# A change to a kernel

A Trainium2 kernel in raw Bass. Each change is traced through the code before it is run; then its result is given, and at the end why.

## The inputs

From the reference program:

~~~python
D_MODEL = 1024
BATCH = 1
SEQ = 512
DEPTH = 1
GDN_HEADS = 8
GDN_HEAD_DIM = 128
GDN_WIDTH = GDN_HEADS * GDN_HEAD_DIM
GDN_CONV = 4
GDN_CHUNK = 64
SC_WIDTH = D_MODEL
SC_CONV = 3
N_EXPERTS = 32
TOP_K = 4
D_FF = D_MODEL
SWIGLU_LIMIT = 7.0
SWIGLU_ALPHA = 1.702
MOE_BLOCK = 128
NORM_EPS = 1e-6
IN_SPLITS = (3 * GDN_WIDTH, GDN_WIDTH, GDN_HEADS, GDN_HEADS, SC_WIDTH, SC_WIDTH, SC_WIDTH, D_MODEL, D_MODEL)
D_IN = 4 * GDN_WIDTH + 2 * GDN_HEADS + 3 * SC_WIDTH + 2 * D_MODEL
kernel_name = 'hybrid_gdn_shortconv_moe_block'
_drawn_inputs = setup_inputs
def setup_inputs(seed: int = 0) -> dict:
    key = jax.random.key(seed)
    ks = jax.random.split(key, 20)
    f32 = jnp.float32
    L = DEPTH
    def nrm(k, shape, fan_in):
        return jax.random.normal(k, shape, f32) * (fan_in ** -0.5)
    def gain(k, shape):
        return 1.0 + 0.02 * jax.random.normal(k, shape, f32)
    def small(k, shape):
        return 0.01 * jax.random.normal(k, shape, f32)
    dt = jnp.exp(jax.random.uniform(ks[6], (L, GDN_HEADS), f32, math.log(1e-3), math.log(1e-1)))
    return {
        'x': jax.random.normal(ks[0], (BATCH, SEQ, D_MODEL), f32),
        'norm_mix_g': gain(ks[1], (L, D_MODEL)),
        'w_in': nrm(ks[2], (L, D_MODEL, D_IN), D_MODEL),
        'gdn_conv_w': nrm(ks[3], (L, GDN_CONV, 3 * GDN_WIDTH), GDN_CONV),
        'gdn_A_log': jnp.log(jax.random.uniform(ks[4], (L, GDN_HEADS), f32, 1.0, 16.0)),
        'gdn_dt_bias': dt + jnp.log(-jnp.expm1(-dt)),
        'gdn_norm_g': gain(ks[5], (L, GDN_HEAD_DIM)),
        'w_o_gdn': nrm(ks[7], (L, GDN_WIDTH, D_MODEL), GDN_WIDTH),
        'sconv_w': nrm(ks[8], (L, SC_CONV, SC_WIDTH), SC_CONV),
        'w_o_sconv': nrm(ks[9], (L, SC_WIDTH, D_MODEL), SC_WIDTH),
        'w_mix_out': nrm(ks[10], (L, D_MODEL, D_MODEL), D_MODEL),
        'norm_ffn_g': gain(ks[11], (L, D_MODEL)),
        'w_router': nrm(ks[12], (L, D_MODEL, N_EXPERTS), D_MODEL),
        'b_router': small(ks[13], (L, N_EXPERTS)),
        'w_gate_up': nrm(ks[14], (L, N_EXPERTS, D_MODEL, 2 * D_FF), D_MODEL),
        'b_gate_up': small(ks[15], (L, N_EXPERTS, 2 * D_FF)),
        'w_down': nrm(ks[16], (L, N_EXPERTS, D_FF, D_MODEL), D_FF),
        'b_down': small(ks[17], (L, N_EXPERTS, D_MODEL)),
        'norm_final_g': gain(ks[18], (D_MODEL,)),
    }
def setup_inputs(seed=0):
    import zlib
    import numpy as np
    out = dict(_drawn_inputs(seed))
    spreads = {}
    factors = {'b_gate_up': 8.0, 'b_down': 8.0, 'norm_final_g': 2.911}
    for name, (base, spread) in spreads.items():
        noise = np.random.default_rng([zlib.crc32(name.encode()), seed]).standard_normal(out[name].shape)
        drawn = base * np.exp(spread * noise) if base else spread * noise
        out[name] = __import__('jax').numpy.asarray(drawn.astype(out[name].dtype))
    for name, factor in factors.items():
        out[name] = (out[name] * factor).astype(out[name].dtype)
    return out
~~~

## The kernel

This version passes the check below. Parts that the changes do not touch are left out, as marked.

~~~python
from contextlib import ExitStack
import concourse.bass as bass
from concourse import mybir
ALU = mybir.AluOpType
ACT = mybir.ActivationFunctionType
AX = mybir.AxisListType.X
F32 = mybir.dt.float32
F32R = mybir.dt.float32r
I32 = mybir.dt.int32
U32 = mybir.dt.uint32
P = 128
SPLIT_PASSES = 3
def wait(eng, sem, value):
    if not isinstance(value, int) or value > 0:
        eng.wait_ge(sem, value)
def col(ap):
    return ap.rearrange("(n a) -> n a", a=1)
def hybrid_block(nc, x, norm_mix_g, w_in, gdn_conv_w, gdn_A_log, gdn_dt_bias, gdn_norm_g, w_o_gdn,
                 sconv_w, w_o_sconv, w_mix_out, norm_ffn_g, w_router, b_router, w_gate_up,
                 b_gate_up, w_down, b_down, norm_final_g, out):
    _, SEQ, D = x.shape
    TT = SEQ // P
    KD = D // P
    HEADS = gdn_A_log.shape[1]
# ... lines 25 to 27 left out
    E = w_router.shape[2]
    TOPK = 4
    EPS = 1e-6
    GW = 512
    GT = GW // P
# ... lines 33 to 41 left out
    BLK = 32
    QB = P // BLK
# ... lines 44 to 48 left out
    ub_d = nc.dram_tensor("inverses_scratch", (TT * HEADS * QB, BLK * BLK), F32, kind="Internal").ap()
    with ExitStack() as ctx:
        def sem(name):
            return ctx.enter_context(nc.semaphore(name))
        mixer_sems = []
        def mixer_sem(name):
            mixer_sems.append(nc.alloc_semaphore(name=name))
            return mixer_sems[-1]
        def keep(name, shape, dt=F32):
            return ctx.enter_context(nc.sbuf_tensor(name, shape, dt))
        ident = keep("ident", [P, P])
        tri = keep("tri", [P, P])
# ... lines 61 to 81 left out
        def mix_sb(name, shape, dt=F32):
            return mixer.enter_context(nc.sbuf_tensor(name, shape, dt))
# ... lines 84 to 87 left out
        def front_sb(name, shape, dt=F32):
            return front.enter_context(nc.sbuf_tensor(name, shape, dt))
        qkvT = front_sb("qkvT", [P, QKV, SEQ])
        p1 = ExitStack()
        def p1_sb(name, shape, dt=F32):
            return p1.enter_context(nc.sbuf_tensor(name, shape, dt))
# ... lines 94 to 146 left out
        with nc.Block() as block:
            @block.sync
            def _(sp):
                n = 0
                for src, rows in ((gdn_conv_w[0].rearrange("j (c p) -> (j c) p", p=P), CONV * QKV),
                                  (sconv_w[0].rearrange("j (c p) -> (j c) p", p=P), SCONV * KD),
                                  (norm_mix_g[0].rearrange("(c p) -> c p", p=P), KD)):
                    sp.dma_start(small_rows[n:n + rows, :], src).then_inc(s_rows, 16)
# ... lines 155 to 157 left out
                def load(g, column):
                    for kq in range(2):
                        wait(sp, s_l, 2 * g + kq - 1)
# ... lines 161 to 178 left out
            def _(pool):
# ... lines 180 to 183 left out
                nc.gpsimd.affine_select(out=ident[:], in_=ident[:], compare_op=ALU.not_equal, fill=1.0, base=0,
                                        pattern=[[-1, P]], channel_multiplier=1).then_inc(s_k, 1)
                nc.gpsimd.affine_select(out=tri[:], in_=tri[:], compare_op=ALU.is_ge, fill=0.0, base=0,
                                        pattern=[[1, P]], channel_multiplier=-1).then_inc(s_k, 1)
                nc.gpsimd.affine_select(out=strict[:], in_=strict[:], compare_op=ALU.is_gt, fill=0.0, base=0,
                                        pattern=[[1, P]], channel_multiplier=-1).then_inc(s_k, 1)
                for lv, n in enumerate(PAIRS):
                    block_of = level_mask[:, lv, :].rearrange("p (b r) -> p b r", r=n)
                    nc.gpsimd.affine_select(out=block_of, in_=block_of, compare_op=ALU.is_ge, fill=0.0, base=0,
                                            pattern=[[-n, P // n], [0, n]], channel_multiplier=1).then_inc(s_k, 1)
                    pool.wait_ge(s_k, 8 + 2 * lv)
                    nc.gpsimd.affine_select(out=block_of, in_=block_of, compare_op=ALU.is_ge, fill=0.0, base=n - 1,
                                            pattern=[[n, P // n], [0, n]], channel_multiplier=-1).then_inc(s_k, 1)
                pool.wait_ge(s_k, 7 + 2 * len(PAIRS))
                nc.gpsimd.tensor_tensor(pair_mask[:], level_mask[:, 1:3, :], level_mask[:, 0:2, :],
                                        ALU.subtract).then_inc(s_k, 1)
            @block.scalar
            def _(act):
# ... lines 202 to 212 left out
                def turned(tiles):
                    for k in tiles:
                        act.wait_ge(s_xT, k + 1)
                        nc.scalar.activation(xT_hi[:, k, :], PS[:, k, :], ACT.Copy, scale=mix_gain(k)).then_inc(s_xh, 1)
                def split(g, parts=range(2)):
                    for kq in parts:
                        act.wait_ge(s_raw[kq], 16 * (g + 1))
                        wait(act, s_grp if kq else s_used, g)
                        nc.scalar.activation(hi[:, kq, :, :], raw[:, kq, :, :], ACT.Copy).then_inc(s_h, 1)
# ... lines 222 to 225 left out
                nc.scalar.activation(wab_hi[:], wab_raw[:], ACT.Copy).then_inc(s_abh, 1)
# ... lines 227 to 240 left out
                nc.scalar.activation(ab[:, :], PS[:, 0, :], ACT.Copy).then_inc(s_ab, 1)
# ... lines 242 to 244 left out
                nc.scalar.activation(decay_rate[0:HEADS, :], decay_rate[0:HEADS, :], ACT.Exp).then_inc(s_dact, 1)
                act.wait_ge(s_dvec, 3)
                nc.scalar.activation(sp_e, sp_n, ACT.Exp).then_inc(s_dact, 1)
# ... lines 248 to 278 left out
            def _(dve):
                steps = [0]
                def link(ins):
                    steps[0] = steps[0] + 1
                    ins.then_inc(s_v, 1)
# ... lines 284 to 299 left out
                def turned(tiles):
                    for k in tiles:
                        dve.wait_ge(s_xh, k + 1)
                        nc.vector.scalar_tensor_tensor(out=xT_lo[:, k, :], in0=PS[:, k, :], scalar=mix_gain(k),
                                                       in1=xT_hi[:, k, :].bitcast(F32), op0=ALU.mult,
                                                       op1=ALU.subtract).then_inc(s_xl, 1)
                def split(g, parts=range(2)):
                    for kq in parts:
                        dve.wait_ge(s_h, 2 * g + kq + 1)
                        nc.vector.tensor_tensor(lo[:, kq, :, :], raw[:, kq, :, :], hi[:, kq, :, :].bitcast(F32),
                                                ALU.subtract).then_inc(s_l, 1)
# ... lines 311 to 314 left out
                nc.vector.tensor_tensor(wab_lo[:], wab_raw[:], wab_hi[:].bitcast(F32), ALU.subtract).then_inc(s_abl, 1)
# ... lines 316 to 349 left out
                def conv(q, s, groups_before):
                    for j in range(GT):
# ... lines 352 to 355 left out
                        for d in range(1, CONV):
                            if d > 1:
                                dve.wait_ge(s_v, first + d - 1)
                            ins = nc.vector.scalar_tensor_tensor(
                                out=a[:, d:], in0=src[:, :SEQ - d], scalar=tap_of(CONV - 1 - d, tile),
                                in1=a[:, d:], op0=ALU.mult, op1=ALU.add)
                            ins.then_inc(s_v if d < CONV - 1 else s_bank[s], 1)
# ... lines 363 to 372 left out
            def _(pe):
# ... lines 374 to 400 left out
                for g in range(FLAT):
                    wait(pe, s_bank[g % 2], GT * (g // 2))
# ... lines 403 to 429 left out
        p1.close()
        HS = HEADS // 2
        BOTH = range(2)
        CHUNKS = range(TT)
        LAST = TT - 1
        TH = TT * HEADS
        p2 = ExitStack()
        def p2_sb(name, shape, dt=F32):
# ... lines 438 to 445 stand in the diff
            return qkvT[:, 0:HEADS, c * P:(c + 1) * P]
        def of_k(c):
            return qkvT[:, HEADS:2 * HEADS, c * P:(c + 1) * P]
        def of_v(c):
            return qkvT[:, 2 * HEADS:3 * HEADS, c * P:(c + 1) * P]
        def half(tile, g):
            return tile[:, HS * g:HS * (g + 1), :]
        def toks(by, c, g):
            return by[:, c * HEADS + HS * g:c * HEADS + HS * (g + 1)]
        def wide(small):
            return small.unsqueeze(2).to_broadcast([P, small.shape[1], P])
        def each(mask):
            return mask.unsqueeze(1).to_broadcast([P, HS, P])
        def blocks_of(scratch, c):
            return scratch.rearrange("(c h b) (j i) -> c b j h i", c=TT, b=QB, i=BLK)[c]
        def column_source(weights, first):
            return weights.rearrange("(k p) c -> p k c", p=P)[:, :, first:first + GW]
        SOURCES = [column_source(w_in_d, GA0), column_source(w_in_d, GBB0),
                   column_source(w_in_d, GA0 + GW), column_source(w_in_d, GBB0 + GW)]
        for weights in (w_o_gdn[0], w_o_sconv[0], w_mix_out[0]):
            SOURCES += [column_source(weights, 0), column_source(weights, GW)]
        raw3 = qkvT[:, 0:2 * GT, :].rearrange("p (q k) c -> p q k c", q=2)
        t_raw = [sem(f"s_raw3_loaded{k}") for k in range(2)]
        Z_SOURCES = [column_source(w_in_d, Z0), column_source(w_in_d, Z0 + GW)]
        p2_psum = ExitStack()
        PB = p2_psum.enter_context(nc.psum_tensor("PB", [P, 8, HS, P], F32))
# ... lines 472 to 478 stand in the diff
        wprod = pa_sb("wprod", [P, (BLK // 2) * (BLK // 2)])
        row_sb = pa_sb("row_sb", [TH, 2, P])
        all_ones = pa_sb("all_ones", [P, P])
        sq_k = zT[:].rearrange("p a b -> p (a b)").rearrange("p (t h d) -> p t h d", t=TT, h=HEADS)
        s_tokT, s_tok, s_ones = mixer_sem("s_gates_turned"), mixer_sem("s_gates_by_token"), mixer_sem("s_ones_half")
        s_gp, s_gc, s_grow = mixer_sem("s_gcum_products"), mixer_sem("s_gcum_copied"), mixer_sem("s_gcum_rows")
        s_gout, s_gin = mixer_sem("s_gcum_rows_out"), [mixer_sem(f"s_gcum_rows_in{c}") for c in CHUNKS]
        s_bout, s_bin = mixer_sem("s_beta_rows_out"), [mixer_sem(f"s_beta_rows_in{c}") for c in CHUNKS]
        s_tk, s_sqk, s_kraw, s_redk = (mixer_sem("s_k_turned"), mixer_sem("s_k_squared"), mixer_sem("s_k_by_token"),
                                       mixer_sem("s_k_summed"))
# ... lines 489 to 498 stand in the diff
                                    mixer_sem("s_inverses_out"))
        s_solved = mixer_sem("s_blocks_solved")
        with nc.Block() as block:
# ... lines 502 to 516 stand in the diff
                for c in CHUNKS:
                    sp.dma_start(aqkT[:, c, :, :].rearrange("p h t -> p (h t)"), grow_d[c].partition_broadcast(P)
                                 ).then_inc(s_gin[c], 16)
                sp.wait_ge(s_brs, 1)
                sp.dma_start(brow_d.rearrange("c (h t) -> (c h) t", t=P), row_sb[:, 1, :]).then_inc(s_bout, 16)
                sp.wait_ge(s_bout, 16)
# ... lines 523 to 552 stand in the diff
            @block.scalar
            def _(act):
                def squares(c):
                    for g in BOTH:
                        act.wait_ge(s_tk, 2 * c + g + 1)
                        nc.scalar.activation(half(sq_k[:, c], g), PB[:, 2 * (c % 2) + g], ACT.Square).then_inc(s_sqk, 1)
                def by_token(c):
# ... lines 560 to 572 stand in the diff
                    for j in range(GT):
                        nc.scalar.activation(zT[:, GT * zg + j, :], PB[:, 4 + j].rearrange("p h d -> p (h d)"), ACT.Silu
                                             ).then_inc(z_bank, 1)
                squares(0)
                by_token(0)
                squares(1)
                by_token(1)
                squares(2)
# ... lines 581 to 595 stand in the diff
                z_out(1)
            @block.vector
            def _(dve):
                steps = [0]
                def link(ins):
                    steps[0] += 1
                    ins.then_inc(s_solve, 1)
                    dve.wait_ge(s_solve, steps[0])
                def sums(c):
# ... lines 605 to 619 stand in the diff
                        dve.wait_ge(s_GA, 2 * c + g + 1)
                        dve.wait_ge(s_decL, 2 * c + g + 1)
                        both = PB[:, 2 * g:2 * g + 2].rearrange("p b (x w) d -> p (b x) w d", w=2)
                        nc.vector.tensor_tensor(half(LT[:, c], g), both[:, :, 1, :], half(LT[:, c], g),
                                                ALU.mult).then_inc(s_LT, 1)
                        nc.vector.tensor_tensor(half(aqkT[:, c], g), both[:, :, 0, :], half(aqkT[:, c], g),
                                                ALU.mult).then_inc(s_AT, 1)
                dve.wait_ge(s_tokT, 1)
                turned = PB[:, 7].rearrange("p t c -> p t c")
                nc.vector.tensor_copy(gtok.rearrange("p (t h) -> p t h", t=TT), turned[:, :, 0:HEADS]).then_inc(s_tok, 1)
                nc.vector.tensor_copy(btok.rearrange("p (t h) -> p t h", t=TT), turned[:, :, 32:32 + HEADS]).then_inc(s_tok, 1)
                sums(0)
# ... lines 632 to 637 stand in the diff
                for c in range(1, TT):
                    sums(c)
                dve.wait_ge(s_redk, 2 * TT)
                nc.vector.tensor_scalar(ssk, ssk, EPS, None, ALU.add).then_inc(s_redk, 1)
                dve.wait_ge(s_redk, 2 * TT + 1)
                nc.vector.reciprocal(inv, ssk).then_inc(s_inv, 1)
                dve.wait_ge(s_inv, 1)
# ... lines 645 to 664 stand in the diff
                                               op1=ALU.mult).then_inc(s_brk, 1)
                dve.wait_ge(s_W, 16)
                link(nc.vector.memset(W[:].rearrange("p j i -> p (j i)")[:, 0:BLK * BLK:BLK + 1], 1.0))
                for k in range(1, BLK - 1):
                    n = BLK - 1 - k
# ... lines 670 to 673 left out
                    if k == 10:
                        z_low(1, 1)
                        dve.wait_ge(s_rk, 1)
                        nc.vector.tensor_tensor(brk, btok, rk, ALU.mult).then_inc(s_brk, 1)
                dve.sem_inc(s_solved, 1)
            @block.tensor
            def _(pe):
                for t in CHUNKS:
                    mm = pe.transpose(PB[:, 7, t, :], ab[:, t * P:(t + 1) * P], ident[:, :])
                mm.then_inc(s_tokT, 1)
                def turn_k(c):
                    for g in BOTH:
# ... lines 686 to 688 left out
                        for h in range(HS):
                            mm = pe.transpose(PB[:, 2 * (c % 2) + g, h, :], of_k(c)[:, HS * g + h, :], ident[:, :])
                        mm.then_inc(s_tk, 1)
                def products(c):
                    for g in BOTH:
                        if c == 0:
                            pe.wait_ge(s_sqk, 2 * LAST if g == 0 else 2 * TT)
                            pe.wait_ge(s_kraw, 2 * LAST)
                            pe.wait_ge(s_brs, 1)
                        else:
                            pe.wait_ge(s_AT, 2 * (c - 1) + g + 1)
                        for h in range(HS):
                            n = HS * g + h
                            mm = pe.matmul(PB[:, 2 * g + h // 2, 2 * (h % 2):2 * (h % 2) + 2, :], of_k(c)[:, n, :],
                                           qkvT[:, n:n + HEADS + 1:HEADS, c * P:(c + 1) * P], start=True, stop=True)
                        mm.then_inc(s_GA, 1)
                def z(zg, ks):
                    for k in ks:
                        kq, kk = k // GT, k % GT
                        if kk == 0:
# ... lines 709 to 715 stand in the diff
                        for j in range(GT):
                            w_hi, w_lo = zhi[:, kq, kk, j * P:(j + 1) * P], zlo[:, kq, kk, j * P:(j + 1) * P]
                            dst = PB[:, 4 + j].rearrange("p h d -> p (h d)")
# ... lines 719 to 729 left out
                pe.matmul(PB[0:TH, 7, 1, :], gtok, tri[:, :], start=True, stop=True)
                pe.matmul(PB[:, 7, 0, 0:TH], tri[:, :], gtok, start=True, stop=True)
                pe.matmul(PB[:, 7, 0, TH:2 * TH], all_ones[:, :], gtok, start=True, stop=True).then_inc(s_gp, 1)
# ... lines 733 to 737 left out
                pe.transpose(PB[0:TH, 0, 0, :], brow, ident[:, :]).then_inc(s_browT, 1)
                products(0)
                z(0, (0, 1))
                products(1)
                z(0, (2,))
                products(2)
                z(0, (3,))
                products(3)
                z(0, (4, 5, 6, 7))
                z(1, range(KD))
        pa.close()
# ... lines 749 to 755 stand in the diff
        state = pb_sb("state", [P, HEADS, P])
        r = pb_sb("r", [P, HEADS, P])
        o = pb_sb("o", [P, 2, HEADS, P])
        sq_o = pb_sb("sq_o", [P, HEADS, P])
        vb = pb_sb("vb", [P, HEADS, P])
        vnew = pb_sb("vnew", [P, HEADS, P])
# ... lines 762 to 768 stand in the diff
        s_UT, s_T, s_Yp, s_Y, s_PT, s_U = (mixer_sem("s_U_turned"), mixer_sem("s_T"), mixer_sem("s_Y_product"),
                                           mixer_sem("s_Y"), mixer_sem("s_PT_product"), mixer_sem("s_U"))
        s_kS, s_r1, s_r, s_qS, s_oS = (mixer_sem("s_k_state"), mixer_sem("s_r_part"), mixer_sem("s_r"),
                                       mixer_sem("s_q_state"), mixer_sem("s_o_state"))
        s_vn, s_vnew, s_oa, s_o = mixer_sem("s_v_new_product"), mixer_sem("s_v_new"), mixer_sem("s_o_product"), mixer_sem("s_o")
# ... lines 774 to 778 left out
            return 4 * c + 2 * lv + g
        def carried(c, g):
            return 2 * (c - 1) + g
# ... lines 782 to 788 stand in the diff
                        sp.dma_start(U[rows, c % 2, :, rows], blocks_of(ub_d, c)[b]).then_inc(s_uin[c % 2], 16)
                sp.wait_ge(s_qS, 2 * LAST)
                for kq in range(2):
                    sp.dma_start(raw3[:, kq, :, :], SOURCES[0][:, kq * GT:(kq + 1) * GT, :]).then_inc(t_raw[kq], 16)
            @block.gpsimd
            def _(pool):
                def masks(c):
                    for lv in PAIR:
                        for g in BOTH:
                            if c >= 1:
                                pool.wait_ge(s_Yp, level(c - 1, lv, g) + 1)
                            nc.gpsimd.tensor_tensor(half(M[:, lv], g), half(LT[:, c], g), each(pair_mask[:, lv, :]),
                                                    ALU.mult).then_inc(s_M, 1)
                def decayed_keys(c):
                    for g in BOTH:
# ... lines 804 to 815 stand in the diff
                        masks(c + 1)
                        if c + 1 < LAST:
                            decayed_keys(c + 1)
                    if 1 <= c < LAST:
                        for g in BOTH:
                            pool.wait_ge(s_qS, carried(c, g) + 1)
                            nc.gpsimd.tensor_tensor(half(state, g), half(state, g), wide(toks(egl, c, g)),
                                                    ALU.mult).then_inc(s_Sd, 1)
                    if c + 2 < TT:
                        clear(c + 2)
# ... lines 826 to 829 left out
            def _(act):
                def q_squares(c):
                    for g in BOTH:
# ... lines 833 to 835 left out
                        nc.scalar.activation(half(o[:, c % 2], g), PB[:, BANK_B + g], ACT.Square).then_inc(s_sqq, 1)
                def turned_back(c, lv):
                    bank = (BANK_A, BANK_C)[lv]
                    for g in BOTH:
                        act.wait_ge(s_UT, level(c, lv, g) + 1)
                        nc.scalar.activation(half(T, g), PB[:, bank + g], ACT.Copy).then_inc(s_T, 1)
                def half_products(c, lv):
                    bank = (BANK_C, BANK_A)[lv]
                    for g in BOTH:
                        act.wait_ge(s_Yp, level(c, lv, g) + 1)
                        nc.scalar.activation(half(Y, g), PB[:, bank + g], ACT.Copy).then_inc(s_Y, 1)
                def values(c):
                    for g in BOTH:
                        act.wait_ge(s_tv, 2 * c + g + 1)
                        if c == 1:
                            act.wait_ge(s_vn, g + 1)
                        elif c >= 2:
                            act.wait_ge(s_r, carried(c - 1, g) + 1)
                        for h in range(HS * g, HS * (g + 1)):
                            n = c * HEADS + h
                            ins = nc.scalar.activation(vb[:, h, :], PB[:, BANK_D + g, h - HS * g, :], ACT.Copy,
                                                       scale=brk[:, n:n + 1])
                        ins.then_inc(s_vb, 1)
# ... lines 859 to 867 left out
                for c in CHUNKS:
# ... lines 869 to 871 left out
                    for g in BOTH:
                        act.wait_ge(s_vn, 2 * c + g + 1)
                        nc.scalar.activation(half(vnew, g), PB[:, BANK_D + g], ACT.Copy).then_inc(s_vnew, 1)
                    if c < LAST:
                        turned_back(c + 1, 1)
                    for g in BOTH:
# ... lines 878 to 880 left out
                        nc.scalar.activation(half(sq_o, g), half(o[:, c % 2], g), ACT.Square).then_inc(s_osq, 1)
# ... lines 882 to 885 left out
            def _(dve):
                def q_sums(c):
                    for g in BOTH:
                        dve.wait_ge(s_sqq, 2 * c + g + 1)
                        nc.vector.tensor_reduce(toks(qeps, c, g), half(o[:, c % 2], g), AX, ALU.add).then_inc(s_redq, 1)
                def inverse(c, lv):
                    bank = (BANK_A, BANK_C)[lv]
                    for g in BOTH:
                        dve.wait_ge(s_PT, level(c, lv, g) + 1)
                        u = half(U[:, c % 2], g)
                        nc.vector.tensor_tensor(u, u, PB[:, bank + g], ALU.add).then_inc(s_U, 1)
                def scale_o(c):
                    dve.wait_ge(s_opow, c + 1)
                    for g in BOTH:
                        nc.vector.tensor_tensor(half(o[:, c % 2], g), half(o[:, c % 2], g),
                                                wide(o_norm[:, 2, HS * g:HS * (g + 1)]), ALU.mult).then_inc(s_on, 1)
# ... lines 902 to 913 left out
                nc.vector.tensor_scalar(qeps, qeps, EPS, EPS * P, ALU.add, ALU.mult).then_inc(s_qeps, 1)
                inverse(0, 1)
                for c in CHUNKS:
                    if c >= 1:
                        for g in BOTH:
# ... lines 919 to 923 left out
                            nc.vector.tensor_tensor(half(r, g), half(vb, g), half(r, g), ALU.subtract).then_inc(s_r, 1)
# ... lines 925 to 930 left out
                    if c < LAST:
                        inverse(c + 1, 0)
                        for g in BOTH:
                            dve.wait_ge(s_Sp, 2 * c + g + 1)
                            if c == 0:
                                nc.vector.tensor_copy(half(state, g), PB[:, BANK_D + g]).then_inc(s_S, 1)
# ... lines 937 to 940 left out
                    for g in BOTH:
                        dve.wait_ge(s_oa, 2 * c + g + 1)
                        out_half = half(o[:, c % 2], g)
                        if c == 0:
                            nc.vector.tensor_copy(out_half, PB[:, BANK_B + g]).then_inc(s_o, 1)
                        else:
                            dve.wait_ge(s_oS, carried(c, g) + 1)
                            nc.vector.tensor_tensor(out_half, PB[:, BANK_B + g], out_half, ALU.add).then_inc(s_o, 1)
# ... lines 949 to 964 left out
            def _(pe):
# ... lines 966 to 984 left out
                def turn_U(c, lv):
                    bank = (BANK_A, BANK_C)[lv]
                    for g in BOTH:
                        if lv == 0:
                            pe.wait_ge(s_uin[c % 2], 16 * QB * (c // 2 + 1))
# ... lines 990 to 993 left out
                        turn(bank, g, U[:, c % 2]).then_inc(s_UT, 1)
# ... lines 995 to 1002 left out
                def inverse(c, lv):
                    bank = (BANK_A, BANK_C)[lv]
                    for g in BOTH:
                        pe.wait_ge(s_Y, level(c, lv, g) + 1)
                        product(bank, g, Y, U[:, c % 2]).then_inc(s_PT, 1)
# ... lines 1008 to 1024 left out
                for c in CHUNKS:
# ... lines 1026 to 1038 left out
                    for g in BOTH:
                        pe.wait_ge(s_U, level(c, 1, g) + 1)
                        if c == 0:
                            pe.wait_ge(s_vb, g + 1)
                            product(BANK_D, g, U[:, 0], vb).then_inc(s_vn, 1)
                        else:
                            pe.wait_ge(s_r, carried(c, g) + 1)
                            product(BANK_D, g, U[:, c % 2], r).then_inc(s_vn, 1)
# ... lines 1047 to 1055 left out
                    for g in BOTH:
# ... lines 1057 to 1061 left out
                        product(BANK_B, g, aqkT[:, c], vnew).then_inc(s_oa, 1)
# ... lines 1063 to 1071 left out
        def p3_sb(name, shape, dt=F32):
            return p3.enter_context(nc.sbuf_tensor(name, shape, dt))
# ... lines 1074 to 1089 left out
        GATES, YA, YB, MIX = 0, 4, 6, 8
# ... lines 1091 to 1109 left out
        with nc.Block() as block:
# ... lines 1111 to 1129 left out
            def _(pool):
                pool.wait_ge(s_sq3, 1)
                nc.gpsimd.memset(stat3[:, 3, 0:1], -0.5).then_inc(s_eps3, 1)
                for t in range(TT):
                    mean, base, rstd = (stat3[:, n, t:t + 1] for n in range(3))
                    pool.wait_ge(s_sq3, t + 1)
                    nc.gpsimd.tensor_scalar(base, mean, EPS, None, ALU.add).then_inc(s_eps3, 1)
                    pool.wait_ge(s_eps3, t + 2)
                    nc.gpsimd.tensor_tensor(rstd, base, stat3[:, 3, 0:1], ALU.pow).then_inc(s_rstd3, 1)
            @block.scalar
            def _(act):
                def split(g):
                    for kq in range(2):
                        act.wait_ge(t_raw[kq], 16 * (g + 1))
                        wait(act, t_grp if kq else t_used, g)
                        nc.scalar.activation(hi3[:, kq, :, :], raw3[:, kq, :, :], ACT.Copy).then_inc(t_h, 1)
                split(0)
                for g in range(N3):
                    if g + 1 < N3:
                        split(g + 1)
                    if g == GATES + 1:
                        for k in range(KD):
                            nc.scalar.activation(out_hi[:, k, :], zT[:, k, :], ACT.Copy).then_inc(s_oh, 1)
# ... lines 1153 to 1158 left out
                    if g == YA - 1:
                        act.wait_ge(s_yin, 16)
                        for k in range(KD):
                            nc.scalar.activation(xT_hi[:, k, :], ybT[:, k, :], ACT.Copy).then_inc(s_yh, 1)
                    if YB <= g < MIX:
                        for j in range(GT):
                            k = GT * (g - YB) + j
                            act.wait_ge(s_merge, k + 1)
                            nc.scalar.activation(out_hi[:, k, :], gateA[:, k, :], ACT.Copy).then_inc(s_mh, 1)
                def turned(t):
                    act.wait_ge(s_xn2T, t + 1)
                    for q in range(2):
                        nc.scalar.activation(xn2T[:, GT * q:GT * (q + 1), t * P:(t + 1) * P],
                                             PS3[:, 2 * (t % 2) + q, :].rearrange("p (k s) -> p k s", s=P),
                                             ACT.Copy).then_inc(s_xn2c, 1)
                def squares(t):
                    act.wait_ge(s_hrow, TT + t + 1)
                    wait(act, s_sq3, t)
# ... lines 1177 to 1184 left out
            def _(dve):
# ... lines 1186 to 1197 left out
                def split(g):
                    for kq in range(2):
                        dve.wait_ge(t_h, 2 * g + kq + 1)
                        nc.vector.tensor_tensor(lo3[:, kq, :, :], raw3[:, kq, :, :], hi3[:, kq, :, :].bitcast(F32),
                                                ALU.subtract).then_inc(t_l, 1)
                split(0)
                for g in range(N3):
                    if g + 1 < N3:
                        split(g + 1)
                    if g == GATES + 1:
                        for k in range(KD):
                            dve.wait_ge(s_oh, k + 1)
                            nc.vector.tensor_tensor(out_lo[:, k, :], zT[:, k, :], out_hi[:, k, :].bitcast(F32),
                                                    ALU.subtract).then_inc(s_ol, 1)
# ... lines 1212 to 1218 left out
                    for j in range(GT):
# ... lines 1220 to 1235 left out
                        elif g >= MIX:
# ... lines 1237 to 1239 left out
                            rows = h_rows[:, j, GW * (g - MIX):GW * (g - MIX + 1)]
# ... lines 1241 to 1327 left out
        bias = keep("bias", [P, 2 * D], F32R)
# ... lines 1329 to 1338 left out
        def r_sb(name, shape, dt=F32):
            return route.enter_context(nc.sbuf_tensor(name, shape, dt))
# ... lines 1341 to 1352 left out
        e_f, pos, blk, blk2, blk3, item, within, row, d4, ex4, tok4, sums = (small[:, n, :] for n in range(12))
# ... lines 1354 to 1386 left out
        with nc.Block() as block:
            @block.sync
            def _(sp):
                for half in range(2):
                    rows = slice(E * half, E * half + E)
# ... lines 1392 to 1396 left out
            def _(pool):
# ... lines 1398 to 1407 left out
                for half in range(2):
                    rows = slice(E * half, E * half + E)
# ... lines 1410 to 1820 left out
~~~

## The check

Each version is built for the chip and then run in the instruction-level simulator with its race detector on. The run must end, and the outputs must be finite and agree with the reference within bounds. A version can fail by a data race, a semaphore race, a deadlock, NaN or inf, wrong values, a read of memory that it has not written, or a refusal by the build. The simulator fills memory that was never written with NaN and refuses most reads of bytes that still belong to an earlier tile. The race detector takes semaphore waits and drains, with what follows from them, as order. Queue order serves between TensorE's matmuls and transposes, except in the row-tile case below; on another engine it does not order a compute instruction's write after an earlier compute instruction's read, whatever the distance. It also counts as data races, when nothing orders them, two engines on one PSUM bank and 32-partition quadrant, reads included; two matmuls from different row tiles of one tiling mode into one bank and quadrant; and two Pool instructions in which different Q7 cores both read or both write the same 16 partitions, the cores being counted from each operand's start partition. A wait on an engine's compute instruction covers its earlier compute instructions. Most reads of SBUF or PSUM bytes last written under another tensor's name are refused, padding included.

## Change 1, to the kernel above

~~~diff
--- before.py
+++ after.py
@@ -438,8 +438,9 @@
             return p2.enter_context(nc.sbuf_tensor(name, shape, dt))
         aqkT = p2_sb("aqkT", [P, TT, HEADS, P])
         LT = p2_sb("LT", [P, TT, HEADS, P])
-        by_tok = p2_sb("by_tok", [P, 13, TH])
-        gtok, btok, gc, eg, egl, ekd, ssk, rk, brk, ebk, qeps, brow, inv = (by_tok[:, n, :] for n in range(13))
+        by_tok = p2_sb("by_tok", [P, 14, TH])
+        gtok, btok, gc, eg, egl, ekd, ssk, rk, brk, ebk, qeps, brow, inv, ngc = (by_tok[:, n, :] for n in range(14))
+        U = p2_sb("U", [P, 2, HEADS, P])
         minus_half = p2_sb("minus_half", [P, TH])
         kd = ybT[:].rearrange("p h (t d) -> p t h d", t=TT)
         def of_q(c):
@@ -472,7 +473,7 @@
         pa = ExitStack()
         def pa_sb(name, shape, dt=F32):
             return pa.enter_context(nc.sbuf_tensor(name, shape, dt))
-        zraw = pa_sb("zraw", [P, 2, GT, GW])
+        zraw = pa_sb("zraw", [P, GT, GW])
         zhi = pa_sb("zhi", [P, 2, GT, GW], F32R)
         zlo = pa_sb("zlo", [P, 2, GT, GW], F32R)
         W = pa_sb("W", [P, BLK, BLK])
@@ -489,10 +490,11 @@
         s_inv, s_brow, s_browT, s_brs = (mixer_sem("s_k_inverse_norms"), mixer_sem("s_beta_over_norms"),
                                          mixer_sem("s_beta_rows_turned"), mixer_sem("s_beta_rows"))
         s_rk, s_brk = mixer_sem("s_k_norms"), mixer_sem("s_beta_norms")
-        s_diff, s_exp, s_small = mixer_sem("s_decay_diff"), mixer_sem("s_decay_exp"), mixer_sem("s_small_exps")
+        s_exp, s_small = mixer_sem("s_decay_exp"), mixer_sem("s_small_exps")
+        s_uz, s_uin = mixer_sem("s_U_zeroed"), [mixer_sem(f"s_U_loaded{n}") for n in range(2)]
         s_tri, s_decL = mixer_sem("s_decay_causal"), mixer_sem("s_decay_beta")
         s_GA, s_AT, s_LT = mixer_sem("s_qk_kk_products"), mixer_sem("s_aqkT"), mixer_sem("s_LT")
-        s_zraw = [mixer_sem(f"s_z_weights_loaded{k}") for k in range(2)]
+        s_zraw = mixer_sem("s_z_weights_loaded")
         z_h, z_l, z_used, z_grp, z_bank = (mixer_sem("s_z_hi"), mixer_sem("s_z_lo"), mixer_sem("s_z_chunk_used"),
                                            mixer_sem("s_z_group_done"), mixer_sem("s_z_banks_read"))
         s_nb, s_W, s_solve, s_ub = (mixer_sem("s_blocks_out"), mixer_sem("s_blocks_in"), mixer_sem("s_solve_step"),
@@ -502,15 +504,14 @@
             @block.sync
             def _(sp):
                 def load_z(zg, kq):
-                    wait(sp, z_l, 2 * zg + kq - 1)
-                    sp.dma_start(zraw[:, kq, :, :], Z_SOURCES[zg][:, kq * GT:(kq + 1) * GT, :]).then_inc(s_zraw[kq], 16)
+                    wait(sp, z_l, 2 * zg + kq)
+                    sp.dma_start(zraw[:], Z_SOURCES[zg][:, kq * GT:(kq + 1) * GT, :]).then_inc(s_zraw, 16)
                 def blocks_out(c):
                     sp.wait_ge(s_LT, 2 * c + 2)
                     for b in range(QB):
                         rows = slice(b * BLK, (b + 1) * BLK)
                         sp.dma_start(blocks_of(nb_d, c)[b], LT[rows, c, :, rows]).then_inc(s_nb, 16)
                 load_z(0, 0)
-                load_z(0, 1)
                 sp.wait_ge(s_grow, 1)
                 sp.dma_start(grow_d.rearrange("c (h t) -> (c h) t", t=P), row_sb[:, 0, :]).then_inc(s_gout, 16)
                 sp.wait_ge(s_gout, 16)
@@ -523,30 +524,37 @@
                 for c in CHUNKS:
                     sp.dma_start(LT[:, c, :, :].rearrange("p h t -> p (h t)"), brow_d[c].partition_broadcast(P)
                                  ).then_inc(s_bin[c], 16)
+                load_z(0, 1)
+                blocks_out(0)
+                blocks_out(1)
                 load_z(1, 0)
-                blocks_out(0)
-                load_z(1, 1)
-                for c in range(1, TT):
-                    blocks_out(c)
+                blocks_out(2)
+                blocks_out(3)
                 sp.wait_ge(s_nb, 16 * QB * TT)
                 sp.dma_start(W[:].rearrange("p j i -> p (j i)"), nb_d).then_inc(s_W, 16)
+                load_z(1, 1)
                 sp.wait_ge(s_solved, 1)
                 sp.dma_start(ub_d, W[:].rearrange("p j i -> p (j i)")).then_inc(s_ub, 16)
                 sp.wait_ge(s_ub, 16)
+                for c in range(2):
+                    sp.wait_ge(s_uz, c + 1)
+                    for b in range(QB):
+                        rows = slice(b * BLK, (b + 1) * BLK)
+                        sp.dma_start(U[rows, c, :, rows], blocks_of(ub_d, c)[b]).then_inc(s_uin[c], 16)
+                for c in range(2):
+                    sp.wait_ge(s_uin[c], 16 * QB)
             @block.gpsimd
             def _(pool):
                 nc.gpsimd.memset(all_ones[:], 1.0).then_inc(s_ones, 1)
                 nc.gpsimd.memset(minus_half[:], -0.5).then_inc(s_ones, 1)
+                for c in range(2):
+                    nc.gpsimd.memset(U[:, c], 0.0).then_inc(s_uz, 1)
                 for c in CHUNKS:
                     for g in BOTH:
                         pool.wait_ge(s_exp, 2 * c + g + 1)
-                        nc.gpsimd.tensor_tensor(half(aqkT[:, c], g), half(aqkT[:, c], g), each(tri[:]),
-                                                ALU.mult).then_inc(s_tri, 1)
-                    for g in BOTH:
-                        pool.wait_ge(s_bin[c], 16)
-                        pool.wait_ge(s_tri, 2 * c + g + 1)
-                        nc.gpsimd.tensor_tensor(half(LT[:, c], g), half(LT[:, c], g), half(aqkT[:, c], g),
-                                                ALU.mult).then_inc(s_decL, 1)
+                        nc.gpsimd.affine_select(out=half(aqkT[:, c], g), in_=half(aqkT[:, c], g), compare_op=ALU.is_ge,
+                                                fill=0.0, base=0, pattern=[[0, HS], [1, P]], channel_multiplier=-1
+                                                ).then_inc(s_tri, 1)
                 pool.wait_ge(s_redk, 2 * TT + 1)
                 pool.wait_ge(s_ones, 2)
                 nc.gpsimd.tensor_tensor(rk, ssk, minus_half[:], ALU.pow).then_inc(s_rk, 1)
@@ -560,13 +568,16 @@
                     for g in BOTH:
                         nc.scalar.activation(half(kd[:, c], g), PB[:, 2 * (c % 2) + g], ACT.Copy).then_inc(s_kraw, 1)
                 def exps(c):
-                    for g in BOTH:
-                        act.wait_ge(s_diff, HEADS * c + HS * g + HS)
-                        nc.scalar.activation(half(aqkT[:, c], g), half(aqkT[:, c], g), ACT.Exp).then_inc(s_exp, 1)
+                    act.wait_ge(s_gin[c], 16)
+                    for g in BOTH:
+                        for h in range(HS * g, HS * (g + 1)):
+                            n = c * HEADS + h
+                            ins = nc.scalar.activation(aqkT[:, c, h, :], aqkT[:, c, h, :], ACT.Exp, bias=ngc[:, n:n + 1])
+                        ins.then_inc(s_exp, 1)
                 def z_hi(zg, kq):
-                    act.wait_ge(s_zraw[kq], 16 * (zg + 1))
+                    act.wait_ge(s_zraw, 16 * (2 * zg + kq + 1))
                     wait(act, z_grp if kq else z_used, zg)
-                    nc.scalar.activation(zhi[:, kq, :, :], zraw[:, kq, :, :], ACT.Copy).then_inc(z_h, 1)
+                    nc.scalar.activation(zhi[:, kq, :, :], zraw[:], ACT.Copy).then_inc(z_h, 1)
                 def z_out(zg):
                     act.wait_ge(z_grp, zg + 1)
                     act.wait_ge(s_redk, 2 * TT)
@@ -581,15 +592,13 @@
                 squares(3)
                 by_token(2)
                 z_hi(0, 0)
-                act.wait_ge(s_gc, 3)
+                act.wait_ge(s_gc, 4)
                 nc.scalar.activation(eg, gc, ACT.Exp).then_inc(s_small, 1)
                 nc.scalar.activation(egl, egl, ACT.Exp).then_inc(s_small, 1)
                 nc.scalar.activation(ekd, ekd, ACT.Exp).then_inc(s_small, 1)
-                exps(0)
-                exps(1)
+                for c in CHUNKS:
+                    exps(c)
                 z_hi(0, 1)
-                exps(2)
-                exps(3)
                 z_hi(1, 0)
                 z_out(0)
                 z_hi(1, 1)
@@ -605,15 +614,15 @@
                     for g in BOTH:
                         dve.wait_ge(s_sqk, 2 * c + g + 1)
                         nc.vector.tensor_reduce(toks(ssk, c, g), half(sq_k[:, c], g), AX, ALU.add).then_inc(s_redk, 1)
-                def differences(c):
-                    dve.wait_ge(s_gin[c], 16)
-                    for h in range(HEADS):
-                        row = aqkT[:, c, h, :]
-                        nc.vector.tensor_scalar(row, row, gc[:, c * HEADS + h:c * HEADS + h + 1], 0.0, ALU.subtract,
-                                                ALU.min).then_inc(s_diff, 1)
+                def decayed_gates(c):
+                    dve.wait_ge(s_bin[c], 16)
+                    for g in BOTH:
+                        dve.wait_ge(s_tri, 2 * c + g + 1)
+                        nc.vector.tensor_tensor(half(LT[:, c], g), half(LT[:, c], g), half(aqkT[:, c], g),
+                                                ALU.mult).then_inc(s_decL, 1)
                 def z_low(zg, kq):
                     dve.wait_ge(z_h, 2 * zg + kq + 1)
-                    nc.vector.tensor_tensor(zlo[:, kq, :, :], zraw[:, kq, :, :], zhi[:, kq, :, :].bitcast(F32),
+                    nc.vector.tensor_tensor(zlo[:, kq, :, :], zraw[:], zhi[:, kq, :, :].bitcast(F32),
                                             ALU.subtract).then_inc(z_l, 1)
                 def products(c):
                     for g in BOTH:
@@ -632,6 +641,7 @@
                 dve.wait_ge(s_gp, 1)
                 nc.vector.tensor_copy(row_sb[:, 0, :], PB[0:TH, 7, 1, :]).then_inc(s_grow, 1)
                 nc.vector.tensor_copy(gc, PB[:, 7, 0, 0:TH]).then_inc(s_gc, 1)
+                nc.vector.tensor_scalar(ngc, PB[:, 7, 0, 0:TH], -1.0, None, ALU.mult).then_inc(s_gc, 1)
                 nc.vector.tensor_copy(egl, PB[:, 7, 0, TH:2 * TH]).then_inc(s_gc, 1)
                 dve.wait_ge(s_gc, 1)
                 nc.vector.tensor_tensor(ekd, PB[:, 7, 0, TH:2 * TH], gc, ALU.subtract).then_inc(s_gc, 1)
@@ -645,20 +655,17 @@
                 dve.wait_ge(s_tok, 2)
                 nc.vector.scalar_tensor_tensor(out=brow, in0=btok, scalar=-1.0, in1=inv, op0=ALU.mult,
                                                op1=ALU.mult).then_inc(s_brow, 1)
-                dve.wait_ge(s_gc, 3)
-                differences(0)
+                z_low(0, 0)
                 dve.wait_ge(s_browT, 1)
                 nc.vector.tensor_copy(row_sb[:, 1, :], PB[0:TH, 0, 0, :]).then_inc(s_brs, 1)
-                differences(1)
-                z_low(0, 0)
-                differences(2)
-                differences(3)
-                products(0)
+                for c in range(2):
+                    decayed_gates(c)
+                    products(c)
                 z_low(0, 1)
-                products(1)
-                products(2)
+                for c in range(2, TT):
+                    decayed_gates(c)
+                    products(c)
                 z_low(1, 0)
-                products(3)
                 dve.wait_ge(s_brow, 1)
                 dve.wait_ge(s_small, 3)
                 nc.vector.scalar_tensor_tensor(out=ebk, in0=brow, scalar=-1.0, in1=eg, op0=ALU.mult,
@@ -709,7 +716,7 @@
                             pe.wait_ge(z_l, 2 * zg + kq + 1)
                         if k == 0:
                             if zg == 0:
-                                pe.wait_ge(s_gc, 3)
+                                pe.wait_ge(s_gc, 4)
                                 pe.wait_ge(s_grow, 1)
                             else:
                                 pe.wait_ge(z_bank, GT * zg)
@@ -749,7 +756,6 @@
         pb = ExitStack()
         def pb_sb(name, shape, dt=F32):
             return pb.enter_context(nc.sbuf_tensor(name, shape, dt))
-        U = pb_sb("U", [P, 2, HEADS, P])
         T = pb_sb("T", [P, HEADS, P])
         Y = pb_sb("Y", [P, HEADS, P])
         M = pb_sb("M", [P, 2, HEADS, P])
@@ -762,7 +768,6 @@
         o_norm = pb_sb("o_norm", [P, 3, HEADS])
         PAIR = range(2)
         BANK_A, BANK_B, BANK_C, BANK_D = 0, 2, 4, 6
-        s_uz, s_uin = mixer_sem("s_U_zeroed"), [mixer_sem(f"s_U_loaded{n}") for n in range(2)]
         s_tv, s_vb, s_tq, s_sqq, s_redq = (mixer_sem("s_v_turned"), mixer_sem("s_vb"), mixer_sem("s_q_turned"),
                                            mixer_sem("s_q_squared"), mixer_sem("s_q_summed"))
         s_M, s_kd, s_Sd = mixer_sem("s_pair_masked"), mixer_sem("s_kd"), mixer_sem("s_state_decayed")
@@ -782,7 +787,7 @@
         with nc.Block() as block:
             @block.sync
             def _(sp):
-                for c in CHUNKS:
+                for c in range(2, TT):
                     sp.wait_ge(s_uz, c + 1)
                     for b in range(QB):
                         rows = slice(b * BLK, (b + 1) * BLK)
@@ -804,12 +809,9 @@
                         nc.gpsimd.tensor_tensor(half(kd[:, c], g), half(kd[:, c], g), wide(toks(ekd, c, g)),
                                                 ALU.mult).then_inc(s_kd, 1)
                 def clear(c):
-                    if c >= 2:
-                        pool.wait_ge(s_vn, 2 * (c - 2) + 2)
+                    pool.wait_ge(s_vn, 2 * (c - 2) + 2)
                     nc.gpsimd.memset(U[:, c % 2], 0.0).then_inc(s_uz, 1)
-                clear(0)
                 masks(0)
-                clear(1)
                 decayed_keys(0)
                 for c in CHUNKS:
                     if c < LAST:
~~~

### Trace

1. Hunks in diff order.
   - `by_tok` grows to 14 rows, adding `ngc`. `U` moves from `pb` to `p2`.
   - `zraw` becomes one 4x512 buffer, and `s_zraw` one semaphore.
   - `s_diff` goes. `s_uz` and `s_uin` are made earlier.
   - SP: `load_z` order and waits change, `blocks_out` is reordered, and the loads of U for chunks 0 and 1 move here.
   - Pool: two memsets of U are added; `affine_select` replaces the `tri` product; the `LT` product leaves.
   - ACT: `exps` takes `bias=ngc` per head, and all four chunks run before `z_hi(0, 1)`.
   - DVE: `differences` goes, `decayed_gates` arrives, `ngc` is written, `z_low(0, 0)` moves up.
   - PE and ACT wait for `s_gc` 4.
   - Second block: `U`, its semaphores, and the clears and loads of chunks 0 and 1 are removed.

2. Space. U is 2*8*128*4 = 8192 bytes per partition. `zraw` drops from 16384 to 8192. `by_tok` grows by 32*4 = 128. So `p2`+`pa` and `p2`+`pb` each grow by 128 bytes. The full total cannot be formed from the printed lines; growth is small.

3. `s_gc`. Increments on DVE in order: `gc` 1, `ngc` 2, `egl` 3, `ekd` 4. `dve.wait_ge(s_gc, 1)` before `ekd` still covers `gc`, its only SBUF input. ACT waits for 4 before `eg`, the in-place exponential of `egl`, and every bias read. PE waits for 4 before `z` overwrites bank 7, so the four DVE reads of that bank that raise `s_gc` are finished. The `ngc` instruction has one PSUM input, an immediate, and an fp32 SBUF output: legal on DVE.

4. Does the single `zraw` let a load overwrite live data? `load_z(zg, kq)` waits `z_l` >= 0, 1, 2, 3. Each `z_low` follows `z_h`, so `z_l` = n means both ACT and DVE have read load n-1. The next load cannot start before that, hence only one DMA is in flight on `s_zraw`, and ACT's 16, 32, 48, 64 each name one load. The shared-semaphore hazard that the Trainium skill's DMA page describes needs two in flight, which does not occur.

5. Hang check, first trips.
   - SP issues load 0, waits `s_grow`, then sends the gate rows.
   - ACT does `z_hi(0, 0)`, then `exps` needing `s_gc` 4 and `s_gin`.
   - DVE writes `brow`, does `z_low(0, 0)` (`z_l`=1), waits `s_browT`, writes `row_sb` (`s_brs`).
   - SP, past `s_brs`, loads LT, then `load_z(0, 1)` finds `z_l`=1.
   - DVE `decayed_gates(0)` needs `s_bin[0]` and `s_tri` 1, 2, from Pool after `s_exp` 1, 2. `products(0)` needs `s_GA` 1, 2, which PE gives after `s_brs`.

   Whatever the unprinted PE lines before the `brow` transpose wait for, DVE's new position adds only a wait on `z_h` 1, which rests on ACT and the first load.

6. Middle. PE does `z(0, (0, 1))` with `z_l` 1, then `products(1)` after `s_AT` 1, 2. DVE finishes chunk 1 and `z_low(0, 1)`; that needs `z_h` 2, from ACT after `exps(3)` and 32 on `s_zraw`. No exponential needs DVE's later chunks. SP passes `blocks_out(1)` at `s_LT` 4, then load 2 at `z_l` 2.

7. Last. PE's `z(0, (2,))` and `z(0, (3,))` use the first half only, so `products(2)` and `products(3)` need no later load. ACT `z_hi(1, 0)` takes 48 and `z_used` 1. DVE `z_low(1, 0)` raises `z_l` to 3 after `products(3)`. SP waits `s_nb` 256, issues W, then load 3 on `z_l` 3. DVE's solve waits `s_W`, and at k=10 `z_low(1, 1)` needs `z_h` 4, behind load 3 and `z_grp` 1. PE completed group 0 on `z_l` 2. No cycle.

8. LT and `aqkT` order. Pool's old waits on `s_bin` and `s_tri` are now DVE's, in `decayed_gates`. `products` waits `s_decL` 2c+g+1 before it rewrites LT, and before it writes the `aqkT` half that the gate product read. That closes DVE's write after an earlier read and its read after a write. Pool's `affine_select` waits `s_exp`, raised on the last of four heads, whose wait covers the earlier three.

9. U. Pool's memset fills all of `U[:, c]` under U's own name; SP waits `s_uz` c+1, and `s_ub` for the DRAM source. Four loads give 64, awaited at the end of the block. In the next block PE's `16 * QB * (c // 2 + 1)` is 64 for chunks 0 and 1, already met, and 128 for 2 and 3. The `clear(c + 2)` calls wait `s_vn` 2c+2 and raise `s_uz` to 3 and 4, which `range(2, TT)` awaits. Counts carry over, since nothing printed clears them between blocks.

10. Values. `[[0, HS], [1, P]]` with multiplier -1 keeps t >= p, as `tri` does, and a zero step already stands in `level_mask`. The exponent is row[t] - gc[p], as before, but `ALU.min` with 0 is gone. For t < p it is positive. `A` reaches 16 and dt 0.1, so a head may lose more than 89 across 128 tokens, and the exponential would be inf there. Does inf reach a product? The old mask by multiplication would give inf*0 = NaN; the `fill=0.0` select replaces those elements before `s_tri`, on which the only later readers depend. Kept elements have t >= p, where gc is non-increasing, so dropping the clamp alters at most rounding on the diagonal. An inf may still stand in `aqkT` for a moment; only a check of intermediates for inf would object, and whether this seed draws such a head is not on the page.

11. Weighing. Order, counts, space and values all close. The riskiest new access is the unclamped exponential in `exps`; `fill=0.0` in Pool's `affine_select`, with DVE's wait on `s_tri`, closes it for every consumer. The remaining doubt is an objection to the transient inf itself, which would be E. The forecast is a pass.

Verdict before the run: it passes the check (chance of passing: 75 in 100).

### Result

The version produced NaN or inf.

~~~text
NonfiniteError: dt.float32@aqkT_set+768:[[4096, 128], [1, 128]]_acted has 2775 nonfinite elements, 16.937255859375%
~~~

## Trying a fix

Step 10 found this inf, and step 11 wrongly let it pass: the message refuses the `Exp` output itself. `aqkT_set+768` is chunk 0, head 6; 2775 of its 128 by 128 elements overflow. The future elements must be masked before the exponential, not after.

~~~diff
--- before.py
+++ after.py
@@ -552,7 +552,7 @@
                 for c in CHUNKS:
                     for g in BOTH:
-                        pool.wait_ge(s_exp, 2 * c + g + 1)
+                        pool.wait_ge(s_gin[c], 16)
                         nc.gpsimd.affine_select(out=half(aqkT[:, c], g), in_=half(aqkT[:, c], g), compare_op=ALU.is_ge,
-                                                fill=0.0, base=0, pattern=[[0, HS], [1, P]], channel_multiplier=-1
+                                                fill=-1e30, base=0, pattern=[[0, HS], [1, P]], channel_multiplier=-1
                                                 ).then_inc(s_tri, 1)
                 pool.wait_ge(s_redk, 2 * TT + 1)
@@ -569,6 +569,6 @@
                         nc.scalar.activation(half(kd[:, c], g), PB[:, 2 * (c % 2) + g], ACT.Copy).then_inc(s_kraw, 1)
                 def exps(c):
-                    act.wait_ge(s_gin[c], 16)
-                    for g in BOTH:
+                    for g in BOTH:
+                        act.wait_ge(s_tri, 2 * c + g + 1)
                         for h in range(HS * g, HS * (g + 1)):
                             n = c * HEADS + h
@@ -618,5 +618,5 @@
                     dve.wait_ge(s_bin[c], 16)
                     for g in BOTH:
-                        dve.wait_ge(s_tri, 2 * c + g + 1)
+                        dve.wait_ge(s_exp, 2 * c + g + 1)
                         nc.vector.tensor_tensor(half(LT[:, c], g), half(LT[:, c], g), half(aqkT[:, c], g),
                                                 ALU.mult).then_inc(s_decL, 1)
~~~

Pool fills t < p with -1e30 once the rows have landed; adding `ngc` leaves that finite, and `Exp` gives 0. Kept exponents are at most rounding above 0. The order becomes `s_gin`, `s_tri`, `s_exp`, `s_decL`, with unchanged counts and no new tile, and Pool now waits for the load alone, so no cycle appears. What remains is a later fault that the early stop hid, chiefly in the moved U or the single `zraw`. Chance of passing: 85 in 100.

The patched version passed the check.

The run confirms that with the select before `Exp` all values stay finite and the reordered waits pass; the patched version was not run on a chip. The patch cures the fault and gives up no part of the change: `ALU.min` stays out and the three hunks work as one. That the kept exponents stay within rounding of zero or below rests on the gates' sign, which is set in left-out lines; the run shows only that none of them overflowed. "must be masked before the exponential" is too strong: a clamp there also bounds the exponent, as `ALU.min` did in the first kernel.

## Why change 1 failed

The deciding rule comes from the check and its message: an `Exp` output written with inf already fails, whatever replaces it later. Before the change, `ALU.min` with 0.0 in `differences` held each exponent at or below zero, so the later product with `tri` met only finite numbers.

On a chip (not run) the code indicates no harm: the select replaces those elements before `decayed_gates` or `products` reads them.

The trace in hindsight. Step 10 holds: it found the inf and said that a check of intermediates would object. Step 11 went wrong in its weighing: it let `fill=0.0` close the matter for the consumers and kept the objection only as a "remaining doubt", although the check lists "NaN or inf" as a failure without limiting it to the outputs.

Step 10 rightly left open "whether this seed draws such a head". Its bounds give 16 * 0.1 * 128 = 204.8 with `dt` taken alone, and the gate's own code is in left-out lines. That shows only that an overflow is possible; that this seed draws one is known from the run.

The counts in steps 3, 4 and 9 hold on recount, and the patched version leaves them as they were.

To carry over. When a change removes a clamp before an exponential and masks afterwards, bound the exponent on the elements to be discarded too: under this check an inf in the `Exp` output fails when it is written, even if a later select replaces it.
